# A change to a kernel

A Trainium2 kernel in raw Bass. Each change is traced through the code before it is run; then its result is given, and at the end why.

## The inputs

From the reference program:

~~~python
D_MODEL = 1024
BATCH = 1
SEQ = 512
DEPTH = 2
HEAD_DIM = 64
N_Q_HEADS = 12
N_KV_HEADS_A = 4
N_MEM_HEADS = 4
N_MEM = 256
MIX_WIDTH = (N_Q_HEADS + N_MEM_HEADS) * HEAD_DIM
W_IN_A = (N_Q_HEADS + 2 * N_KV_HEADS_A + N_MEM_HEADS) * HEAD_DIM
W_IN_B = (3 * N_Q_HEADS + N_MEM_HEADS) * HEAD_DIM
WINDOW = 128
BLOCK = 128
GRID_W = 64
NA_ROWS_MAX = 8
NA_COLS = 16
D_FF = -(-8 * D_MODEL // (3 * 256)) * 256
N_LAYERS_A = (DEPTH + 1) // 2
N_LAYERS_B = DEPTH // 2
EPS = 1e-6
NEG_INF = -1e30
N_META = 16
D_CONV = 512
CONV_A_WIDTH = 3
DN_HEADS = 4
DN_HEAD_DIM = 128
DN_DIM = DN_HEADS * DN_HEAD_DIM
DN_CONV_WIDTH = 4
DN_CHUNK = 64
D_MIX = D_CONV + DN_DIM
IN_DIM = 3 * D_CONV + 4 * DN_DIM + 2 * DN_HEADS
SWA_HEADS = 16
SWA_KV_HEADS = 4
SWA_HEAD_DIM = 64
SWA_WINDOW = 128
SWA_BLOCK = 128
D_FF_2 = 2816
FFN_CONV_WIDTH = 3
N_EVEN = (DEPTH + 1) // 2
N_ODD = DEPTH // 2
_drawn_inputs = setup_inputs
def setup_inputs(seed=0):
    out = dict(first_inputs(seed))
    for name, value in second_inputs(seed + 1).items():
        if name != "x":
            out[name + "_2"] = value
    return out
def setup_inputs(seed=0):
    import zlib
    import numpy as np
    out = dict(_drawn_inputs(seed))
    spreads = {}
    factors = {'norm_mix': 3.776,
     'norm_mem': 8.0,
     'sink_a': 78.351,
     'dn_norm_w_2': 3.446,
     'swa_q_norm_w_2': 8.0,
     'swa_k_norm_w_2': 8.0,
     'swa_sinks_2': 8.0}
    for name, (base, spread) in spreads.items():
        noise = np.random.default_rng([zlib.crc32(name.encode()), seed]).standard_normal(out[name].shape)
        drawn = base * np.exp(spread * noise) if base else spread * noise
        out[name] = __import__('jax').numpy.asarray(drawn.astype(out[name].dtype))
    for name, factor in factors.items():
        out[name] = (out[name] * factor).astype(out[name].dtype)
    return out
~~~

## The kernel

This version passes the check below. Parts that the changes do not touch are left out, as marked.

~~~python
import math
from contextlib import ExitStack, contextmanager
import concourse.bass as bass
from concourse import mybir
P = 128
D = 1024
DT = D // P
META = 16
SEQ = 512
TOK = META + SEQ
HALF = TOK // 2
MEM = 256
HD = 64
FF_T = 2816 // P
FF_G = 2
FF_J = FF_T // FF_G
UP, DOWN = DT, FF_J
EPS = 1e-6
NEG = -1e30
RING = 2
BANK = 512
KEY_STEP = P + META
# ... lines 23 to 30 left out
DN_H = 4
# ... lines 32 to 38 left out
    def __init__(self, kind, slab0, pair0, tile0, tn0, ffn0, col0, val0, h, blk=None, pre=None, post=None, to=None,
                 nf=None, nv=None, nt=None, blocks=None, bias=None, sink=None, qt=None, kt=None, group=None, y=None,
                 layer=None, conv=None, y2=None, what=None, n=None):
        self.kind, self.blk, self.layer = kind, blk, layer
        self.slab0, self.pair0 = slab0, pair0
        self.tile0, self.tn0, self.ffn0, self.col0, self.val0 = tile0, tn0, ffn0, col0, val0
        self.h, self.to, self.pre, self.post = h, to, pre, post
        self.nf, self.nv = nf, nv
        self.nt, self.blocks, self.bias, self.sink = nt, blocks, bias, sink
        self.qt, self.kt, self.group, self.y = qt, kt, group, y
        self.conv, self.y2, self.what, self.n = conv, y2, what, n
# ... lines 50 to 55 left out
    def __init__(self, n, sq0, gain, blk, dual=False):
        self.n, self.sq0, self.gain, self.blk, self.dual = n, sq0, gain, blk, dual
def plan():
# ... lines 59 to 62 left out
    def slabs(n, size):
        kinds.extend([size] * n)
        c["slab"] += n
    def add(kind, **kw):
        kw.setdefault("h", side[0])
        out.append(Stage(kind, **{k + "0": v for k, v in c.items()}, **kw))
        return out[-1]
    def norm(gain, blk, dual=False):
# ... lines 71 to 82 left out
    def tail(gain, blk, layer, conv, following, mixed=False, woven=False):
# ... lines 84 to 91 left out
        for _ in range(FF_G):
# ... lines 93 to 99 left out
    a_blocks = [dict(q=META + P * b, nq=P, keys=[(META + P * max(b - 1, 0), P * (min(b + 1, 3) - max(b - 1, 0) + 1))],
                     chunks=[(P * i, P, max(b - 1, 0) + i) for i in range(min(b + 1, 3) - max(b - 1, 0) + 1)],
                     bias=P if b == 0 else 0) for b in range(4)]
    n_blocks = [dict(q=META, nq=P, keys=[(META, EDGE)], chunks=[(SHIFT, P, 0), (0, SHIFT, 3)], bias=BAND)]
    for b in (1, 2):
        n_blocks.append(dict(q=META + P * b, nq=P, keys=[(META + P * b - SHIFT, BAND)],
                             chunks=[(0, P, b - 1), (P, P, b)], bias=0))
    n_blocks.append(dict(q=META + P * 3, nq=P, keys=[(TOK - EDGE, EDGE)], chunks=[(0, P, 2), (P, SHIFT, 4)],
                         bias=BAND + EDGE))
# ... lines 109 to 112 left out
    for b in range(1, 4):
        s_blocks.append(dict(q=META + P * b, nq=P, keys=[(KEY_STEP * (b - 1), P + KEY_STEP)],
                             chunks=[(0, P, b - 1), (KEY_STEP, P, b), (P, META, 4)], bias="band"))
# ... lines 116 to 125 left out
    slabs(2 * 2, UP)
    att(nt=6, blocks=n_blocks, bias="rpb", sink=None, qt=0, kt=6, group=1, y=0, layer=1)
    out[-1].by_cols = out[-1].woven = True
# ... lines 129 to 140 stand in the diff
    out[-1].queries = ()
    c["tn"] += 4
# ... lines 143 to 149 left out
CHUNKS = [(0, META)] + [(META + P * b, P) for b in range(4)]
def levels_of(c):
    return [s for s in range(1, LEVELS) if (1 << s) < CHUNKS[c][1]]
def delta_steps():
    tail = dict(pe=["vks", "kt", "vn", "o", "s"], dve=["res", "kd", "s1", "s"], act=["vn", "o"], pool=["ke", "qe"])
    at, seen = {}, {}
# ... lines 156 to 167 stand in the diff
        for s in levels_of(c):
            last = s == levels_of(c)[-1]
# ... lines 170 to 176 left out
def build(nc, d):
# ... lines 178 to 182 left out
    with ctx:
        def sb(name, shape, dt=f32):
            return ctx.enter_context(nc.sbuf_tensor(name, shape, dt))
        def sem(name):
            return ctx.enter_context(nc.semaphore(name))
        x = sb("x", [P, DT, TOK])
        raw = sb("raw", [P, RING, DOWN * P])
        w_hi = sb("w_hi", [P, RING, DOWN * P], f32r)
        w_lo = sb("w_lo", [P, RING, DOWN * P], f32r)
        cst = sb("cst", [P, d["consts"].shape[1]])
        ident, ones, halves, tri = (cst[:, i * P:(i + 1) * P] for i in range(4))
# ... lines 194 to 206 left out
        dn_gain, q_gain, k_gain, eps_col = (vec[:, o + 60 + i:o + 61 + i] for i in range(4))
# ... lines 208 to 232 left out
        small = region("small", 13664)
        h_at, wide_at = [0, WIDE], [2 * DT * TOK, 0]
        h_hi, h_lo, act_hi, act_lo, qk, val, y_sb = [], [], [], [], [], [], []
# ... lines 236 to 258 left out
        qkv = big("qkv", [P, 12, TOK], f32, even_at)
        zed = big("zed", [P, DN_H, TOK])
        conv_y = big("conv_y", [P, 4, TOK])
        bias_sb = small("bias_sb", [P, 2, 2, BAND + 2 * EDGE], f32, 0)
        y_gap = small("y_gap", [P, 2, SEQ], f32r)
        for e in range(2):
            tiles = [y_gap if t is None else t for t in yw_hi[e]]
# ... lines 266 to 280 left out
        normed_o = small("normed_o", [P, 2, TOK])
# ... lines 282 to 287 left out
        four = [P, DN_H, P]
# ... lines 289 to 292 left out
        z_m = small("z_m", sides)
        a_ts, a_offs, x_ms, x_ts = ([small(f"{n}{e}", sides) for e in range(2)] for n in ("a_t", "a_off", "x_m", "x_t"))
        x_fulls = [small(f"x_full{e}", four) for e in range(2)]
# ... lines 296 to 301 stand in the diff
        first_level, first_level_t, side_ident = level_mask[LEVELS - 2:]
        ba = sb("ba", [P, 5, 8])
# ... lines 304 to 311 left out
        ps = ctx.enter_context(nc.psum_tensor("ps", [P, 8 * BANK], f32))
        def bank(k):
            return ps[:, k * BANK:(k + 1) * BANK]
        def chunks(blk):
            return {0: [(0, 0, MEM)], 1: [(0, META, SEQ)], 2: [(0, 0, HALF), (BANK, HALF, HALF)],
                    3: [(0, META - 4, HALF - 6), (BANK, META + HALF - 10, HALF - 6)]}[blk]
        def acc(s, blk):
            v = ps[:, s * 2 * BANK:(s + 1) * 2 * BANK]
            if blk >= 2:
                return v.rearrange("p (c n) -> p c n", c=2)[:, :, 0:chunks(blk)[0][2]]
            return v[:, 0:chunks(blk)[0][2]]
        def halves_of(t, blk):
            return t.rearrange("p (c n) -> p c n", c=2) if blk >= 2 else t
# ... lines 325 to 330 left out
        def span(blk):
            return slice(chunks(blk)[0][1], chunks(blk)[-1][1] + chunks(blk)[-1][2])
# ... lines 333 to 338 stand in the diff
            return (ym_hi[st.h], ym_lo[st.h]) if st.mixed else (h_hi[st.h], h_lo[st.h])
        def columns(a, k, t0, n):
# ... lines 341 to 364 left out
        hi_done, lo_done, pe_done = sem("hi_done"), sem("lo_done"), sem("pe_done")
        acc_free = [sem(f"acc_free{s}") for s in range(RING)]
# ... lines 367 to 381 left out
        ba_done, ba_dve, ba_act, gate_made = sem("ba_done"), sem("ba_dve"), sem("ba_act"), sem("gate_made")
        ba_kept, ba_turned = sem("ba_kept"), sem("ba_turned")
        tn_sq, tn_ms, tn_rt, tn_r, tn_out = (sem(n) for n in ("tn_sq", "tn_ms", "tn_rt", "tn_r", "tn_out"))
        head_step, head_ready, head_hi, head_lo, gated_hi, gated_lo = (
            sem(n) for n in ("head_step", "head_ready", "head_hi", "head_lo", "gated_hi", "gated_lo"))
        d_sem = {(part, engine): sem(f"{part}_{engine}") for part in ("pre", "levels", "tail")
                 for engine in ("pe", "dve", "act", "pool")}
# ... lines 389 to 396 left out
        PIECES = 6
# ... lines 398 to 402 left out
        class Chunk:
            def __init__(self, c):
                self.c, (self.t0, self.n) = c, CHUNKS[c]
                self.tok = slice(self.t0, self.t0 + self.n)
                self.levels = levels_of(c)
                self.a_t, self.x_m, self.x_t = a_ts[c % 2], x_ms[c % 2], x_ts[c % 2]
                self.a_off, self.x_full = a_offs[c % 2], x_fulls[c % 2]
                self.sides = [slice(0, SIDE), slice(SIDE, P)] if self.n > SIDE else [slice(0, self.n)]
                self.w = min(self.n, SIDE)
                self.inverse = self.x_full if self.n > SIDE else self.x_t
                self.sq1 = (slice(0, self.n), slice(None), slice(0, self.w))
                self.qk_t, self.erow = qk_ts[c % 3], erows[c % 3]
                self.elast = elasts[:, c % 3, :]
                self.sq4 = (slice(0, self.n), slice(None), slice(0, self.n))
            def after(self, engine, part, maker, name):
                engine.wait_ge(d_sem[part, maker], dn_at[part, maker, self.c, name])
        def rounds():
            for r in range(-1, len(CHUNKS) + 1):
                for i in range(PIECES):
                    mid = Chunk(r) if 0 <= r < len(CHUNKS) else None
                    here = mid if mid and i < len(mid.levels) else None
# ... lines 424 to 429 stand in the diff
                nb = len(st.blocks)
                self.b, self.slot, self.tile_slot = pos % nb, pos % 2, pos // nb
# ... lines 432 to 502 left out
            def stream(upto):
                nonlocal at
                upto = min(upto, n_slabs)
                while at < upto:
                    size = kinds[at]
                    end = at
                    while end < upto and kinds[end] == size:
                        end += 2
                    src, first, q0 = d["slabs8" if size == UP else "slabs11"], seen[size], at // 2
                    with sp.Fori(0, (end - at) // 2) as i:
                        for s in range(RING):
                            load_slabs(i + q0, s, size, src, 2 * i + first + s)
                    seen[size] += end - at
                    at = end
# ... lines 517 to 560 left out
        def _(pool):
            def split_lo(q, s, size, parts=(0, 1)):
                for n, (a, b) in enumerate(((0, size // 2), (size // 2, size))):
                    if n not in parts:
                        continue
                    pool.wait_ge(hi_done, 2 * (2 * q + s) + n + 1)
                    nc.gpsimd.tensor_tensor(w_lo[:, s, a * P:b * P], raw[:, s, a * P:b * P],
                                            w_hi[:, s, a * P:b * P].bitcast(f32), ALU.subtract).then_inc(lo_done, 1)
            at = 0
            def streamed(upto):
                nonlocal at
                at = upto
            def stream(upto):
                nonlocal at
                upto = min(upto, n_slabs)
                while at < upto:
                    size, end = kinds[at], at
                    while end < upto and kinds[end] == size:
                        end += 2
                    q0 = at // 2
                    with pool.Fori(0, (end - at) // 2) as i:
                        for s in range(RING):
                            split_lo(i + q0, s, size)
                    at = end
# ... lines 585 to 693 left out
            def attend(st, nxt, nv):
# ... lines 695 to 741 left out
                tile(st.nt, prepare(nxt) if nxt else None, 0)
                for b in range(nb - 3, nb):
# ... lines 744 to 766 stand in the diff
                            here.after(pool, "pre", "act", "at")
                            if here.c:
                                past = Chunk(here.c - 1)
                                past.after(pool, "levels", "pe", ("z", past.levels[-1]))
                        elif i >= 2:
                            here.after(pool, "levels", "pe", ("z", s - 2))
                        if 1 << s < SIDE:
                            over_heads(a_lv[0:n, s % 2, :, 0:w], here.a_t[here.sq1],
                                       all_heads(level_mask[s - 1], n, w), ALU.mult, "levels")
                    if new and i == 2:
                        new.after(pool, "pre", "act", "e")
                        over_heads(em_t[new.sq4], e_m[new.sq4], all_heads(tri, new.n, new.n), ALU.mult, "pre")
                    if mid and i == 4:
                        k = mid
                        if old:
                            old.after(pool, "tail", "pe", "o")
                        over_heads(k_era[:, :, 0:k.n], qkv[:, 4:8, k.tok], k.erow[:, :, 0:k.n], ALU.mult, "tail")
                        over_heads(q_era[:, :, 0:k.n], qkv[:, 0:4, k.tok], k.erow[:, :, 0:k.n], ALU.mult, "tail")
                    if new and i == 5:
                        n, w = new.n, new.w
                        new.after(pool, "pre", "dve", "m")
                        unit = all_heads(side_ident, n, w)
                        over_heads(new.x_m[new.sq1], unit, new.x_m[new.sq1], ALU.subtract, "pre")
                        new.after(pool, "pre", "act", "at")
                        over_heads(new.x_t[new.sq1], new.a_t[new.sq1], all_heads(first_level_t, n, w),
                                   ALU.mult, "pre")
                        new.after(pool, "pre", "pool", "first")
# ... lines 794 to 806 stand in the diff
                    if not woven_rest(st):
                        attend_woven(st)
# ... lines 809 to 814 left out
        def _(act):
            def split_hi(q, s, size=UP, parts=(0, 1)):
                if isinstance(q, int) and 2 * q + s >= n_slabs:
                    return
                act.wait_ge(raw_full[s], 16 * q + 16)
                if not (isinstance(q, int) and q == 0):
                    act.wait_ge(pe_done, 2 * q + s - 1)
                for n, (a, b) in enumerate(((0, size // 2), (size // 2, size))):
                    if n in parts:
                        nc.scalar.activation(w_hi[:, s, a * P:b * P], raw[:, s, a * P:b * P], ACT.Copy)\
                            .then_inc(hi_done, 1)
# ... lines 826 to 1074 left out
            def even(st):
# ... lines 1076 to 1101 left out
                for j in range(8):
                    s = j % 2
                    nc.scalar.activation(sq[:, s, :], qkv[:, j, :], ACT.Square).then_inc(tn_sq, 1)
                    split_hi(q0 + 9 + j // 2, s)
                    act.wait_ge(tn_ms, st.tn0 + j + 1)
                    if j >= 2:
                        act.wait_ge(tn_out, st.tn0 + j - 1)
                    nc.scalar.activation(halves_of(root[:, s, :], 2), acc(3, 2), ACT.Ln, bias=eps_col)\
                        .then_inc(tn_rt, 1)
                    act.wait_ge(tn_rt, st.tn0 + j + 1)
# ... lines 1112 to 1120 stand in the diff
                def pair(i):
                    j = 2 * i + st.tn0
                    for s in range(RING):
                        act.wait_ge(acc_free[s], i + q0 + 1)
                        nc.scalar.activation(head_sq[:, s, :], qk[st.h][:, HEAD_TILES[2 * i + s], :], ACT.Square)\
                            .then_inc(tn_sq, 1)
# ... lines 1127 to 1138 left out
            def tile_norm(st):
                buf, segs, scale = tn_segments(st)
                done = st.tn0
                for start, n, _ in segs:
                    def body(i):
# ... lines 1144 to 1146 left out
                        for s in range(RING):
# ... lines 1148 to 1151 left out
                            nc.scalar.activation(halves_of(root[:, s, :], 2), acc(2 + s, 2), ACT.Ln, scale=scale,
                                                 bias=eps_col).then_inc(tn_rt, 1)
                        for s in range(RING):
                            act.wait_ge(tn_rt, 2 * i + s + done + 1)
                            nc.scalar.activation(root[:, s, :], root[:, s, :], ACT.Exp, scale=-0.5).then_inc(tn_r, 1)
                        for s in range(RING):
                            act.wait_ge(head_ready, 2 * i + s + 1)
                            nc.scalar.activation(h_hi[st.h][:, 4 + 2 * i + s, :], normed_o[:, s, :], ACT.Copy)\
                                .then_inc(head_hi, 1)
# ... lines 1161 to 1167 stand in the diff
                def level(k, s):
                    k.after(act, "levels", "pe", ("z", s))
                    p = slice(0, k.n) if 1 << s < SIDE else slice(SIDE, P)
                    nc.scalar.activation(z_m[p, :, 0:k.w], quad(4, k.w)[p], ACT.Copy).then_inc(d_sem["levels", "act"], 1)
# ... lines 1172 to 1175 left out
                                .then_inc(d_sem["levels", "act"], 1)
                def tail(k, i):
                    done = d_sem["tail", "act"]
# ... lines 1179 to 1184 left out
                def pre(k, i):
                    n, done = k.n, d_sem["pre", "act"]
# ... lines 1187 to 1194 left out
                    if i == 4:
                        k.after(act, "pre", "pe", "at")
                        for p in k.sides:
                            nc.scalar.activation(k.a_t[p, :, 0:k.w], quad(0, n)[p, :, p], ACT.Copy).then_inc(done, 1)
# ... lines 1199 to 1201 left out
                    if i == 5:
                        if k.c + 1 < len(CHUNKS):
# ... lines 1204 to 1216 stand in the diff
                elif st.kind == "proj":
                    first_pair(st)
# ... lines 1219 to 1229 left out
                elif st.kind == "even":
                    even(st)
# ... lines 1232 to 1238 stand in the diff
                pe.wait_ge(lo_done, 2 * (2 * q + s) + 1)
                if not isinstance(q, int) or q >= 1:
                    pe.wait_ge(acc_free[s], q)
            def second_half(q, s):
                pe.wait_ge(lo_done, 2 * (2 * q + s) + 2)
# ... lines 1244 to 1291 left out
            def many(q0, n, blk, hi, lo, **kw):
                with pe.Fori(0, n) as i:
                    for s in range(RING):
                        slab(i + q0, s, blk, hi, lo, **kw)
# ... lines 1296 to 1531 left out
            def even(st):
# ... lines 1533 to 1543 left out
                for j in range(8):
                    slab(q0 + 8 + j // 2, j % 2, 2, hi, lo)
                    pe.wait_ge(tn_sq, st.tn0 + j + 1)
# ... lines 1547 to 1549 left out
                    last.then_inc(tn_ms, 1)
                    if j == 0:
                        pe.wait_ge(ba_kept, 1)
                        for c, (t0, n) in enumerate(CHUNKS):
# ... lines 1554 to 1560 stand in the diff
                for _, n, _ in segs:
                    with pe.Fori(0, n // 2) as i:
                        for s in range(RING):
                            pe.wait_ge(tn_sq, 2 * i + s + done + 1)
                            for po, to, m in chunks(2):
                                last = nc.tensor.matmul(ps[:, (4 + 2 * s) * BANK + po:(4 + 2 * s) * BANK + po + m],
                                                        ones, sq[:, s, to:to + m], start=True, stop=True)
# ... lines 1568 to 1573 stand in the diff
                    return last
                def turn(out, src, n):
                    for h in range(DN_H):
                        last = nc.tensor.transpose(out[:, h, :], src(h), ident[0:n, 0:n])
                    return last
                def on_sides(k, out, lhs, rhs):
                    for h in range(DN_H):
                        for p in k.sides:
                            last = nc.tensor.matmul(out[p, h, :], lhs[p, h, 0:k.w], rhs[p, h, 0:k.w],
                                                    start=True, stop=True)
                    return last.then_inc(d_sem["levels", "pe"], 1)
                def first_product(k, s):
                    if 1 << s == SIDE:
                        k.after(pe, "pre", "act", "off")
                        k.after(pe, "levels", "dve", ("x", s - 1))
                        heads(quad(4, SIDE)[SIDE:P], lambda h: k.a_off[0:SIDE, h, :], lambda h: k.x_m[0:SIDE, h, :])\
                            .then_inc(d_sem["levels", "pe"], 1)
                        return
                    k.after(pe, "levels", "pool", ("am", s))
                    if s == k.levels[0]:
                        k.after(pe, "pre", "pool", "xm")
                        if k.c:
                            past = Chunk(k.c - 1)
                            past.after(pe, "levels", "dve", ("xt", past.levels[-1]))
# ... lines 1598 to 1600 left out
                def second_products(k, s):
# ... lines 1602 to 1606 left out
                    if 1 << s == SIDE:
                        heads(quad(6, SIDE)[0:SIDE], lambda h: z_m[SIDE:P, h, :], lambda h: k.x_t[SIDE:P, h, :])\
# ... lines 1609 to 1615 stand in the diff
                    if i == 0:
                        k.after(pe, "tail", "pool", "qe")
                        pe.wait_ge(gate_made, 5)
# ... lines 1619 to 1631 stand in the diff
                        k.after(pe, "levels", "dve", ("xt", k.levels[-1]))
                        if n > SIDE:
                            k.after(pe, "levels", "act", ("d", k.levels[-1]))
                        heads(quad(7, P)[0:n], lambda h: k.inverse[0:n, h, 0:n], lambda h: res[0:n, h, :]).then_inc(done, 1)
                    if i == 3:
                        k.after(pe, "tail", "act", "vn")
                        for h in range(DN_H):
                            nc.tensor.matmul(quad(3, n)[:, h, :], state[:, h, :], q_era[:, h, 0:n], start=True, stop=False)
# ... lines 1640 to 1646 stand in the diff
                    n, done = k.n, d_sem["pre", "pe"]
                    if i == 0:
# ... lines 1649 to 1651 left out
                        heads(quad(0, n), lambda h: gb[0:n, h, :], lambda h: tri[0:n, 0:n]).then_inc(done, 1)
# ... lines 1653 to 1662 left out
                    if i == 3:
                        k.after(pe, "pre", "dve", "a")
# ... lines 1665 to 1671 stand in the diff
                        tail(old, i)
                    if here:
# ... lines 1674 to 1679 stand in the diff
                elif st.kind == "proj":
                    proj(st)
                elif st.kind == "att":
                    if not woven_rest(st):
# ... lines 1684 to 1694 stand in the diff
                    ffn(st)
                elif st.kind == "even":
# ... lines 1697 to 1702 left out
        def _(dve):
# ... lines 1704 to 1714 left out
            def wait(sem_, value):
                settle()
                dve.wait_ge(sem_, value)
            def stt(*a, **kw):
                settle()
                busy[0] = True
                return nc.vector.scalar_tensor_tensor(*a, **kw)
            def tt(*a, **kw):
                settle()
                busy[0] = True
                return nc.vector.tensor_tensor(*a, **kw)
# ... lines 1726 to 1749 left out
            def ended(q, s):
                wait(pe_done, 2 * q + s + 1)
# ... lines 1752 to 1838 left out
                    tile = HEAD_TILES[2 * i + s] if st.what == "qk" else 2 * i + s
# ... lines 1840 to 1882 left out
                        return bias_sb[:, p.tile_slot, h, c["bias"]:c["bias"] + p.n]
# ... lines 1884 to 1975 left out
                def add(m, i, s):
                    ended(i + q0, s)
                    xm = halves_of(x[:, m, span(blk)], blk)
                    tt(xm, xm, acc(s, blk), ALU.add).then_inc(acc_free[s], 1)
# ... lines 1980 to 2036 left out
            def even(st):
# ... lines 2038 to 2083 left out
                for j in range(4):
# ... lines 2085 to 2092 left out
                    tt(halves_of(padded[:, 0, 3:3 + TOK], 2), halves_of(prod[:, :], 2), acc(1, 2), ALU.mult)\
                        .then_inc(acc_free[1], 1)
# ... lines 2095 to 2097 left out
                wait(ba_act, 4)
                stt(dn_s[:, 3, :, :], dn_s[:, 0, :, :], 0.0, dn_s[:, 3, :, :], ALU.max, ALU.add)
                ts(dn_s[:, 1, :, :], dn_s[:, 1, :, :], 1.0, None, ALU.add)
# ... lines 2101 to 2110 stand in the diff
                for start, n, gain in segs:
                    def body(i):
                        for s in range(RING):
                            j = 2 * i + s + done
                            wait(tn_r, j + 1)
# ... lines 2116 to 2120 left out
                            if counted(2 * i + s - 1):
                                wait(head_lo, 2 * i + s - 1)
                            stt(normed_o[:, s, :], tile, gain, root[:, s, :], ALU.mult, ALU.mult)\
                                .then_inc(tn_out, 1)
# ... lines 2125 to 2127 left out
                        peeled(loop, n // 2, body)
                    else:
# ... lines 2130 to 2136 stand in the diff
                    return m[0:n, 0:n].unsqueeze(1).to_broadcast([n, DN_H, n])
                def after(k, part, maker, name):
                    settle()
                    k.after(dve, part, maker, name)
                def level(k, s):
# ... lines 2142 to 2148 stand in the diff
                    else:
                        tt(k.x_t[k.sq1], k.x_t[k.sq1], quad(6, k.w)[0:n], ALU.subtract).then_inc(done, 1)
                def tail(k, i):
                    n, done = k.n, d_sem["tail", "dve"]
                    if i == 0:
# ... lines 2154 to 2159 stand in the diff
                    if i == 4:
                        after(k, "tail", "pe", "o")
                        tt(state[:, :, :], state[:, :, :], per_token(k.erow[:, :, n - 1], P), ALU.mult).then_inc(done, 1)
                    if i == 5:
                        after(k, "tail", "pe", "s")
                        tt(state[:, :, :], state[:, :, :], quad(2, P), ALU.add).then_inc(done, 1)
                def pre(k, i):
                    n, done = k.n, d_sem["pre", "dve"]
# ... lines 2168 to 2172 left out
                    if i == 2:
# ... lines 2174 to 2177 left out
                        for p in k.sides:
                            pairs = first_level[p, 0:k.w].unsqueeze(1).to_broadcast([p.stop - p.start, DN_H, k.w])
                            tt(k.x_m[p, :, 0:k.w], a_m[p, :, p], pairs, ALU.mult).then_inc(done, 1)
                    if i == 4:
                        after(k, "pre", "pe", "kq")
                        after(k, "pre", "pool", "em")
                        tt(k.qk_t[k.sq4], quad(1, n)[0:n], em_t[k.sq4], ALU.mult).then_inc(done, 1)
                wait(loaded, 16 * N_LOADS + 16)
                fill(state[:, :, :], 0.0).then_inc(gate_made, 1)
# ... lines 2187 to 2199 stand in the diff
                elif st.kind == "proj":
                    proj(st)
# ... lines 2202 to 2208 left out
                elif st.kind == "even":
                    even(st)
# ... lines 2211 to 2217 stand in the diff
    zero = lambda ok: np.where(ok, 0.0, NEG)
    parts = []
# ... lines 2220 to 2225 left out
    parts = [p == c, np.ones((P, P)), p // HD == c // HD, p <= c]
# ... lines 2227 to 2241 left out
def kernel(x, mem, norm_mix, norm_ffn, norm_mem, norm_final, w_in_a, sink_a, w_in_b, rpb_b, w_mem_kv, w_out,
# ... lines 2243 to 2257 left out
        both = np.stack([gate, val], 1).reshape(FF_G, 2 * FF_J, P, DT * P)
# ... lines 2259 to 2265 left out
    def tail(w_o, up, down):
        eight.append(slabs_of(w_o))
        both, dn = ffn_slabs(up, down)
# ... lines 2269 to 2316 left out
~~~

## The check

Each version is built for the chip and then run in the instruction-level simulator with its race detector on. The run must end, and the outputs must be finite and agree with the reference within bounds. A version can fail by a data race, a semaphore race, a deadlock, NaN or inf, wrong values, a read of memory that it has not written, or a refusal by the build. The simulator fills memory that was never written with NaN and refuses most reads of bytes that still belong to an earlier tile.

## Change 1, to the kernel above

~~~diff
--- before.py
+++ after.py
@@ -129,12 +129,12 @@
     slabs(2 * 4, UP)
     tail(4, 1, 1, False, (6, 2, True), woven=True)
     add("even", pre=norms[-1], what="l2")
-    slabs(28, UP)
+    slabs(24, UP)
     c["col"] += 1
     c["tn"] += 8
     add("delta", pre=norms[-1])
-    add("tn", what="head", n=4)
-    c["tn"] += 4
+    slabs(4, UP)
+    c["tn"] += len(CHUNKS)
     tail(7, 2, 0, True, (8, 2))
     proj(4, 2, 2)
     out[-1].what = "qk"
@@ -156,12 +156,13 @@
     def count(part, engine, c, name):
         seen[part, engine] = seen.get((part, engine), 0) + 1
         at[part, engine, c, name] = seen[part, engine]
+    ends = dict(pe=["vks", "vn", "o"], dve=["res"], act=["vn", "o"], pool=["ke", "qe"])
     for c, (_, n) in enumerate(CHUNKS):
         two = n > SIDE
         pre = dict(pe=["rows", "dcol", "kk", "kq", "at"], dve=["dcol", "d", "dlast", "a1", "a"] + (["m0", "m", "qk"] if two else ["m", "qk"]),
                    act=["gb", "erow", "elast", "abs", "e"] + (["at0", "at", "off"] if two else ["at"]),
                    pool=["em", "xm", "first", "xt"])
-        for part, engines in (("pre", pre), ("tail", tail)):
+        for part, engines in (("pre", pre), ("tail", tail if c + 1 < len(CHUNKS) else ends)):
             for engine, names in engines.items():
                 for name in names:
                     count(part, engine, c, name)
@@ -296,6 +297,7 @@
         qk_ts, erows = ([small(f"{n}{e}", four) for e in range(3)] for n in ("qk_t", "erow"))
         a_lv = small("a_lv", [P, 2, DN_H, SIDE])
         neg_ident = small("neg_ident", [P, P])
+        o_sq = small("o_sq", four)
         dn_cst = small("dn_cst", [P, d["dn_consts"].shape[1]], f32, 12416)
         res, v_new = big("res", four, f32, even_at + 20 * TOK), big("v_new", four)
         level_mask = [dn_cst[:, i * SIDE:(i + 1) * SIDE] for i in range(LEVELS + 1)]
@@ -333,6 +335,9 @@
         def quad(k, n):
             return ps[:, k * BANK:k * BANK + DN_H * n].rearrange("p (h n) -> p h n", h=DN_H)
         split_acc = acc(2, 2)
+        gate_acc = ps[:, :].rearrange("p (c n) -> p c n", c=2)[:, :, 3 * BANK:3 * BANK + HALF]
+        def quad_xx(n):
+            return ps[:, 4 * BANK + BANK // 2:4 * BANK + BANK // 2 + DN_H * n].rearrange("p (h n) -> p h n", h=DN_H)
         def outputs(st):
             if st.woven:
                 return yw_hi[st.h], yw_lo[st.h]
@@ -424,6 +429,13 @@
                     old = Chunk(r - 1) if r >= 1 else None
                     new = Chunk(r + 1) if r + 1 < len(CHUNKS) else None
                     yield here, mid, old, new, i
+        def parts():
+            for e, (here, mid, old, new, i) in enumerate(rounds()):
+                r = e // PIECES - 1
+                yield here, mid, old, new, i, e, Chunk(r - 2) if r >= 2 else None
+        GATE_PARTS, GATE_SPLITS = 12, {3: (1, 0, 0), 4: (1, 0, 1), 6: (1, 1, 0), 7: (1, 1, 1), 9: (2, 0, 0),
+                                       10: (2, 0, 1), 12: (2, 1, 0), 13: (2, 1, 1)}
+        LAST = Chunk(len(CHUNKS) - 1)
         class Pair:
             def __init__(self, st, g, pos):
                 self.st, self.g, self.pos = st, g, pos
@@ -744,23 +756,24 @@
                     y_lo(st.nt - 1, b)
             def gated_split(st, m):
                 for s in range(RING):
-                    pool.wait_ge(acc_free[s], st.slab0 // 2)
+                    pool.wait_ge(acc_free[s], st.slab0 // 2 + 2)
                 nc.gpsimd.tensor_copy(h_hi[st.h][:, m, :], conv_y[:, m, :]).then_inc(gated_hi, 1)
                 pool.wait_ge(gated_hi, m + 1)
                 nc.gpsimd.tensor_tensor(h_lo[st.h][:, m, :], conv_y[:, m, :], h_hi[st.h][:, m, :].bitcast(f32),
                                         ALU.subtract).then_inc(gated_lo, 1)
-            def head_split(st):
-                for j in range(4):
-                    pool.wait_ge(head_hi, j + 1)
-                    nc.gpsimd.tensor_tensor(h_lo[st.h][:, 4 + j, :], normed_o[:, j % 2, :],
-                                            h_hi[st.h][:, 4 + j, :].bitcast(f32), ALU.subtract).then_inc(head_lo, 1)
+            def head_split(st, k):
+                pool.wait_ge(head_hi, k.c + 1)
+                nc.gpsimd.tensor_tensor(h_lo[st.h][:, 4:8, k.tok], qkv[:, 8:12, k.tok],
+                                        h_hi[st.h][:, 4:8, k.tok].bitcast(f32), ALU.subtract).then_inc(head_lo, 1)
             def delta(st):
+                for s in range(RING):
+                    split_lo(st.slab0 // 2, s, UP)
                 pool.wait_ge(loaded, 16 * N_LOADS + 16)
                 def over_heads(out, a, b, op, part):
                     nc.gpsimd.tensor_tensor(out, a, b, op).then_inc(d_sem[part, "pool"], 1)
                 def all_heads(m, n, w):
                     return m[0:n, 0:w].unsqueeze(1).to_broadcast([n, DN_H, w])
-                for here, mid, old, new, i in rounds():
+                for here, mid, old, new, i, e, past_o in parts():
                     if here:
                         s, n, w = here.levels[i], here.n, here.w
                         if i == 0:
@@ -794,13 +807,17 @@
                         over_heads(new.x_t[new.sq1], unit, new.x_t[new.sq1], ALU.subtract, "pre")
                     if mid and mid.c and i == 3:
                         gated_split(st, mid.c - 1)
-                stream(st.slab0 + 2)
+                    if e in GATE_SPLITS:
+                        pair, s, part = GATE_SPLITS[e]
+                        split_lo(st.slab0 // 2 + pair, s, UP, (part,))
+                    if past_o and i == 5:
+                        head_split(st, past_o)
+                head_split(st, LAST)
+                streamed(st.slab0 + 6)
             for n, st in enumerate(stages):
                 if st.kind == "delta":
                     stream(st.slab0)
                     delta(st)
-                if st.kind == "tn" and st.what == "head":
-                    head_split(st)
                 if st.kind == "proj":
                     stream(st.slab0 + st.nf + st.nv)
                 if st.kind == "att" and st.woven:
@@ -1112,9 +1129,6 @@
                     nc.scalar.activation(root[:, s, :], root[:, s, :], ACT.Exp, scale=-0.5).then_inc(tn_r, 1)
                     if j == 0:
                         gates()
-                for i in (13, 14):
-                    for s in range(RING):
-                        split_hi(q0 + i, s)
             def heads_norm(st):
                 _, _, scale = tn_segments(st)
                 q0 = st.slab0 // 2
@@ -1161,7 +1175,21 @@
                     act.wait_ge(d_sem["tail", "act"], dn_at["tail", "act", len(CHUNKS) - 1, "o"])
                     peeled(act.Fori, n // 2, body)
                     done += n
-            def delta():
+            def delta(st):
+                def square_o(k):
+                    k.after(act, "tail", "act", "o")
+                    if k.c:
+                        act.wait_ge(tn_out, st.tn0 + k.c)
+                    nc.scalar.activation(o_sq[:, :, 0:k.n], qkv[:, 8:12, k.tok], ACT.Square).then_inc(tn_sq, 1)
+                def root_o(k):
+                    act.wait_ge(tn_ms, st.tn0 + k.c + 1)
+                    nc.scalar.activation(o_sq[:, :, 0:k.n], quad(5, k.n), ACT.Ln, scale=1.0 / P, bias=eps_col)\
+                        .then_inc(tn_rt, 1)
+                    act.wait_ge(tn_rt, st.tn0 + k.c + 1)
+                    nc.scalar.activation(o_sq[:, :, 0:k.n], o_sq[:, :, 0:k.n], ACT.Exp, scale=-0.5).then_inc(tn_r, 1)
+                def head_round(k):
+                    act.wait_ge(tn_out, st.tn0 + k.c + 1)
+                    nc.scalar.activation(h_hi[st.h][:, 4:8, k.tok], qkv[:, 8:12, k.tok], ACT.Copy).then_inc(head_hi, 1)
                 def spread_gate(k):
                     nc.scalar.activation(gb[0:k.n, :, :], gate[:, k.c, :][0:k.n].unsqueeze(2).to_broadcast([k.n, DN_H, P]),
                                          ACT.Copy).then_inc(d_sem["pre", "act"], 1)
@@ -1204,13 +1232,25 @@
                             spread_gate(Chunk(k.c + 1))
                 act.wait_ge(gate_made, 1)
                 spread_gate(Chunk(0))
-                for here, _, old, new, i in rounds():
+                for here, _, old, new, i, e, past_o in parts():
                     if here:
                         level(here, here.levels[i])
                     if old:
                         tail(old, i)
                     if new:
                         pre(new, i)
+                    if e in GATE_SPLITS:
+                        pair, s, part = GATE_SPLITS[e]
+                        split_hi(st.slab0 // 2 + pair, s, UP, (part,))
+                    if past_o and i == 0:
+                        square_o(past_o)
+                    if past_o and i == 2:
+                        root_o(past_o)
+                    if past_o and i == 4:
+                        head_round(past_o)
+                square_o(LAST)
+                root_o(LAST)
+                head_round(LAST)
             for st in stages:
                 if st.kind == "memkv":
                     memkv(st)
@@ -1232,7 +1272,7 @@
                 elif st.kind == "tn":
                     tile_norm(st)
                 elif st.kind == "delta":
-                    delta()
+                    delta(st)
         @block.tensor
         def _(pe):
             def begin(q, s):
@@ -1554,7 +1594,6 @@
                             last = nc.tensor.matmul(bank(4)[0:n, 8 * c:8 * c + 8], sq_sum_f[0:16, t0:t0 + n], ba_fold[:, :],
                                                     start=True, stop=True)
                         last.then_inc(ba_turned, 1)
-                many(q0 + 12, 2, 2, hi, lo)
             def tile_norm(st):
                 buf, segs, _ = tn_segments(st)
                 done = st.tn0
@@ -1568,6 +1607,41 @@
                             last.then_inc(tn_ms, 1)
                     done += n
             def delta(st):
+                def gate_part(t):
+                    m, part = divmod(t, 3)
+                    q, s = st.slab0 // 2 + m // 2, m % 2
+                    if part == 0:
+                        begin(q, s)
+                        pe.wait_ge(acc_free[1 - s], q + s)
+                    for k in range(3 * part, min(3 * part + 3, DT)):
+                        if k == DT // 2:
+                            second_half(q, s)
+                        for w, a in ((w_hi, h_hi[st.h]), (w_hi, h_lo[st.h]), (w_lo, h_hi[st.h])):
+                            for c, (_, to, n) in enumerate(chunks(2)):
+                                last = nc.tensor.matmul(gate_acc[:, c, :], w[:, s, k * P:(k + 1) * P], a[:, k, to:to + n],
+                                                        start=(k == 0 and w is w_hi and a is h_hi[st.h]),
+                                                        stop=(k == DT - 1 and w is w_lo))
+                    if part == 2:
+                        last.then_inc(pe_done, 1)
+                def out_part(s, tiles):
+                    q = st.slab0 // 2 + 2
+                    if tiles[0] == 0:
+                        begin(q, s)
+                        pe.wait_ge(gated_lo, 4)
+                    if tiles[-1] == DT - 1:
+                        second_half(q, s)
+                        pe.wait_ge(head_lo, len(CHUNKS))
+                    for k in tiles:
+                        for w, a in ((w_hi, h_hi[st.h]), (w_hi, h_lo[st.h]), (w_lo, h_hi[st.h])):
+                            for c, (_, to, n) in enumerate(chunks(2)):
+                                last = nc.tensor.matmul(acc(s, 2)[:, c, :], w[:, s, k * P:(k + 1) * P], a[:, k, to:to + n],
+                                                        start=(k == 0 and w is w_hi and a is h_hi[st.h]),
+                                                        stop=(k == DT - 1 and w is w_lo))
+                    if tiles[-1] == DT - 1:
+                        last.then_inc(pe_done, 1)
+                def mean_o(k):
+                    pe.wait_ge(tn_sq, st.tn0 + k.c + 1)
+                    nc.tensor.matmul(quad(5, k.n), ones, o_sq[:, :, 0:k.n], start=True, stop=True).then_inc(tn_ms, 1)
                 def heads(out, lhs, rhs):
                     for h in range(DN_H):
                         last = nc.tensor.matmul(out[:, h, :], lhs(h), rhs(h), start=True, stop=True)
@@ -1609,7 +1683,7 @@
                             .then_inc(d_sem["levels", "pe"], 1)
                         return
                     if s != k.levels[-1]:
-                        on_sides(k, quad(5, k.w), k.x_t, z_m)
+                        on_sides(k, quad_xx(k.w), k.x_t, z_m)
                     on_sides(k, quad(6, k.w), z_m, k.x_t)
                 def tail(k, i):
                     n, done = k.n, d_sem["tail", "pe"]
@@ -1619,13 +1693,16 @@
                         if k.c:
                             Chunk(k.c - 1).after(pe, "tail", "dve", "s")
                             Chunk(k.c - 1).after(pe, "tail", "act", "o")
+                        else:
+                            for s in range(RING):
+                                pe.wait_ge(acc_free[s], st.slab0 // 2 + 2)
                         for h in range(DN_H):
                             nc.tensor.matmul(quad(3, P)[0:n, h, :], k_era[:, h, 0:n], state[:, h, :],
                                              start=True, stop=False)
                             last = nc.tensor.matmul(quad(3, P)[0:n, h, :], qkv[:, 8 + h, k.tok], neg_ident[:, :],
                                                     start=False, stop=True)
                         last.then_inc(done, 1)
-                    if i == 1:
+                    if i == 1 and k.c < LAST.c:
                         turn(quad(2, P)[0:n], lambda h: qkv[:, 4 + h, k.tok], P).then_inc(done, 1)
                     if i == 2:
                         k.after(pe, "tail", "dve", "res")
@@ -1640,7 +1717,7 @@
                             last = nc.tensor.matmul(quad(3, n)[:, h, :], v_new[0:n, h, :], k.qk_t[0:n, h, 0:n],
                                                     start=False, stop=True)
                         last.then_inc(done, 1)
-                    if i == 4:
+                    if i == 4 and k.c < LAST.c:
                         k.after(pe, "tail", "dve", "kd")
                         heads(quad(2, P), lambda h: k_dec[0:n, h, :], lambda h: v_new[0:n, h, :]).then_inc(done, 1)
                 def pre(k, i):
@@ -1665,7 +1742,9 @@
                         turn(quad(0, n)[0:n], lambda h: a_m[0:n, h, 0:n], n).then_inc(done, 1)
                 for s in range(RING):
                     pe.wait_ge(acc_free[s], st.slab0 // 2)
-                for here, _, old, new, i in rounds():
+                for here, _, old, new, i, e, past_o in parts():
+                    if e < GATE_PARTS:
+                        gate_part(e)
                     if here:
                         first_product(here, here.levels[i])
                     if old:
@@ -1674,6 +1753,18 @@
                         second_products(here, here.levels[i])
                     if new:
                         pre(new, i)
+                    if past_o and i == 1:
+                        mean_o(past_o)
+                    if old and old.c == LAST.c and i == 2:
+                        LAST.after(pe, "pre", "dve", "qk")
+                        LAST.after(pe, "pre", "act", "off")
+                        out_part(0, range(0, 2))
+                out_part(0, range(2, 4))
+                mean_o(LAST)
+                LAST.after(pe, "tail", "act", "o")
+                out_part(1, range(0, 4))
+                for s in range(RING):
+                    out_part(s, range(4, DT))
             for st in stages:
                 if st.kind == "memkv":
                     memkv(st)
@@ -1684,11 +1775,10 @@
                         attend(st)
                 elif st.kind == "out" and st.woven:
                     many(st.slab0 // 2 + 1, DT // 2 - 1, st.blk, *outputs(st))
+                elif st.kind == "out" and st.y2:
+                    many(st.slab0 // 2 + 1, DT // 2 - 1, st.blk, *outputs(st))
                 elif st.kind == "out":
-                    if st.y2:
-                        pe.wait_ge(gated_lo, 4)
-                        pe.wait_ge(head_lo, 4)
-                    else:
+                    if True:
                         pe.wait_ge(y_lo_ready, st.pair0)
                     many(st.slab0 // 2, DT // 2, st.blk, *outputs(st))
                 elif st.kind == "ffn":
@@ -2101,10 +2191,6 @@
                 stt(gate[:, :, :], dn_s[:, 3, :, :], -1.0, ea[:, :].unsqueeze(1).to_broadcast([P, 5, DN_H]),
                     ALU.mult, ALU.mult).then_inc(gate_made, 1)
                 recip(beta[:, :, :], dn_s[:, 1, :, :])
-                for j in range(4):
-                    ended(q0 + 12 + j // 2, j % 2)
-                    v = halves_of(conv_y[:, j, :], 2)
-                    tt(v, v, acc(j % 2, 2), ALU.mult).then_inc(acc_free[j % 2], 1)
             def tile_norm(st):
                 buf, segs, _ = tn_segments(st)
                 done = st.tn0
@@ -2130,7 +2216,16 @@
                         with loop(0, n // 2) as i:
                             body(i)
                     done += n
-            def delta():
+            def delta(st):
+                def gate_tile(m):
+                    ended(st.slab0 // 2 + m // 2, m % 2)
+                    v = halves_of(conv_y[:, m, :], 2)
+                    tt(v, v, gate_acc, ALU.mult).then_inc(acc_free[m % 2], 1)
+                def norm_o(k):
+                    wait(tn_r, st.tn0 + k.c + 1)
+                    o = qkv[:, 8:12, k.tok]
+                    stt(o, o, dn_gain, o_sq[:, :, 0:k.n], ALU.mult, ALU.mult)
+                    tt(o, o, zed[:, :, k.tok], ALU.mult).then_inc(tn_out, 1)
                 def per_token(v, m):
                     return v.unsqueeze(2).to_broadcast([v.shape[0], DN_H, m])
                 def all_heads(m, n):
@@ -2142,7 +2237,7 @@
                     n, done = k.n, d_sem["levels", "dve"]
                     if s != k.levels[-1]:
                         after(k, "levels", "pe", ("xx", s))
-                        tt(k.x_m[k.sq1], k.x_m[k.sq1], quad(5, k.w)[0:n], ALU.subtract).then_inc(done, 1)
+                        tt(k.x_m[k.sq1], k.x_m[k.sq1], quad_xx(k.w)[0:n], ALU.subtract).then_inc(done, 1)
                     after(k, "levels", "pe", ("xz", s))
                     if 1 << s == SIDE:
                         ts(k.x_full[0:SIDE, :, SIDE:P], quad(6, SIDE)[0:SIDE], -1.0, None, ALU.mult).then_inc(done, 1)
@@ -2154,6 +2249,8 @@
                         after(k, "tail", "pe", "vks")
                         tt(res[0:n, :, :], quad(3, P)[0:n], per_token(beta[:, k.c, :][0:n], P), ALU.mult)\
                             .then_inc(done, 1)
+                    if k.c == LAST.c:
+                        return
                     if i == 2:
                         after(k, "tail", "pe", "kt")
                         tt(k_dec[0:n, :, :], quad(2, P)[0:n], per_token(k.elast[0:n, :], P), ALU.mult).then_inc(done, 1)
@@ -2187,13 +2284,18 @@
                 ts(neg_ident[:, :], ident, -1.0, None, ALU.mult).then_inc(gate_made, 1)
                 for e in range(2):
                     fill(x_fulls[e][SIDE:P, :, 0:SIDE], 0.0).then_inc(gate_made, 1)
-                for here, _, old, new, i in rounds():
+                for here, _, old, new, i, e, past_o in parts():
                     if here:
                         level(here, here.levels[i])
                     if old:
                         tail(old, i)
                     if new:
                         pre(new, i)
+                    if e < GATE_PARTS and e % 3 == 2:
+                        gate_tile(e // 3)
+                    if past_o and i == 3:
+                        norm_o(past_o)
+                norm_o(LAST)
             for n, st in enumerate(stages):
                 if st.kind == "memkv":
                     memkv(st)
@@ -2211,7 +2313,7 @@
                 elif st.kind == "tn":
                     tile_norm(st)
                 elif st.kind == "delta":
-                    delta()
+                    delta(st)
 def constants():
     import numpy as np
     p, c = np.arange(P)[:, None], np.arange(P)[None, :]
~~~

### Trace

1. The hunks in order.
   - Plan: `even` shrinks from 28 to 24 slabs. `delta` owns 4 slabs and 5 `tn` counts; the `tn` head stage goes.
   - `delta_steps`: the last chunk's tail uses `ends`.
   - New tile `o_sq`; new views `gate_acc` and `quad_xx`; `parts()`, `GATE_SPLITS`, `LAST`.
   - Pool: new threshold in `gated_split`, per-chunk `head_split`, `split_lo` inside delta.
   - Act: the late splits of pairs q0+13 and q0+14 leave `even`; `square_o`, `root_o`, `head_round` and splits enter delta.
   - PE: `gate_part`, `out_part`, `mean_o`; `quad_xx` replaces `quad(5)`; last-chunk tail steps are skipped.
   - DVE: `gate_tile`, `norm_o`, an early return in `tail`.

2. Slab numbering, with q = `st.slab0 // 2` of delta. It equals even's q0+12. Act's `split_hi(q0 + 9 + j // 2, s)` for j=6,7 converts pair q0+12, so pair 0 of delta is rounded in even. Before, even reached q0+14, which was then delta's `slab0 // 2`, so the lookahead keeps its distance. Pool opens delta with `split_lo` of pair 0, and `streamed(st.slab0 + 6)` skips the six slabs handled by hand. PE's out stage starts at its pair 1, because `out_part` has done its pair 0. The counts agree.

3. Does a split wait for a product issued after it? `GATE_SPLITS[3]` is pair 1, s=0. Act waits `pe_done >= 2*(q+1)-1`, the end of gate tile 0, which PE finishes at e=2. Pair 1, s=1 at e=6 needs tile 1 (e=5). Pair 2 at e=9 needs tile 2 (e=8), and at e=12 needs tile 3 (e=11). PE's tile 2 begins at e=6 and needs the low half made at e=3; its second half falls in e=7 and needs the one from e=4. Pool follows Act's `hi_done` in the same order. No cycle appears.

4. Gate accumulator. `gate_acc` takes columns 1536..1799 of each 2048-column half: banks 3 and 7, 264 columns each. All four tiles share it. Tile 1 waits `acc_free[0] >= q+1`, tile 2 waits `acc_free[1] >= q+1`, and DVE increments those in `gate_tile` after e=2 and e=5. DVE's wait is on `pe_done`, raised by part 2. The first tail is chunk 0 at e=12, and its new `else` waits both `acc_free` for q+2 before touching bank 3. `quad(7)` follows it on PE, so tail use is closed. The bank used by `dcol` is left out.

5. What held banks 3 and 7 before tile 0? Bank 3 was `acc(1, 2)`, drained by DVE under `acc_free[1]`, which `begin` and its companion line cover. Bank 7 was the second half of `acc(3, 2)`, which Act reads in even: `activation(halves_of(root...), acc(3, 2), ACT.Ln...)`, last at j=7. After the j=7 mean, PE waits only for `acc_free[0]`, `acc_free[1]` at q and `lo_done` of pair 0, s=0, whose high part Act made at j=6. So is the last Ln before the first gate product? `acc_free[1]` comes from DVE's even loop, and whether DVE waits for `tn_r` of j=7 before draining the last slab lies in the left-out lines 2085 to 2092 or 2095 to 2097. The Trainium skill says that TensorE writing and ScalarE reading one bank × quadrant at once collide. The printed lines neither close this nor prove it open; it remains a risk.

6. `quad_xx` occupies columns 256..511 of bank 4 (4×64), beside `quad(4, 64)` in 0..255. PE writes it in `second_products`, which consumes `z_m`, so Act has already read `quad(4)`. The next z product overwrites bank 4 while DVE could still read `quad_xx`. At the half-size step `first_product` waits DVE's ("x", s-1). For the other steps the corresponding wait is left out, but the product uses the `x_m` or `x_t` being updated. Across chunks, `past.after(pe, "levels", "dve", ("xt", ...))` follows every x update. Nothing printed opens a conflict.

7. Norm chain, n=16 for chunk 0 and 128 after. `square_o` at round c+2, i=0 raises `tn_sq`; `mean_o` at i=1 writes bank 5, at most 512 columns; `root_o` at i=2 reads it, waits `tn_rt`, then applies Exp; `norm_o` at i=3 waits `tn_r`; `head_round` at i=4 waits `tn_out`; Pool at i=5 waits `head_hi`. Chunks 0..3 run inside the rounds (r=2..5) and `LAST` after. Each counter gains 5, matching `c["tn"] += len(CHUNKS)`. The single `o_sq` is rewritten only after `wait_ge(tn_out, st.tn0 + k.c)`. The in-place pair in `norm_o` passes through `settle()` between its two ops, which the same-engine read needs.

8. Does the head write spoil an operand of the gate products? `gate_part` reads `h_hi[st.h]` tiles 0..7 until e=11. `gated_split` first writes at e=15 after `acc_free >= q+2`, thus after DVE drained tiles that PE had finished. `head_round` writes tiles 4..7 from r=2, behind chunk 0's `o`, which lies behind PE's same wait. Closed.

9. Last chunk counts. `ends` drops `kt`, `s` (PE) and `kd`, `s1`, `s` (DVE). PE guards i=1 and i=4 with `k.c < LAST.c`; DVE returns after `res`. Printed readers of the dropped names use `k.c - 1` or a guarded branch. The lookups stay valid.

10. `out_part`. For s=0 it uses banks 0 and 1 at r=5, i=2, after LAST's DVE `qk` and Act `off`, the final readers of those pre banks, with no `new` left. For s=1 it uses banks 2 and 3 after Act's `o`; bank 2's last reader, chunk 3's `s`, was awaited in LAST's tail at i=0. `gated_lo` 4 and `head_lo` 5 are both produced. `pe_done` rises for s=0, then s=1, in slab order. The accumulation starts only at k=0 in each bank and shares no bank with `mean_o(LAST)` in bank 5.

11. Space: `o_sq` adds 4×128 words before the fixed `dn_cst` at 12416. Hidden tiles keep the cursor from being formed. Every use is f32 in SBUF, legal for Act, PE and DVE, and Act writes it before PE's first read.

12. Weighing: counts, reuse and end conditions close on printed lines. The riskiest new access is the first bank 7 write by `gate_part(0)` against even's last Ln, covered only through DVE's `acc_free` order. A pass is the likelier forecast; a failure would most plausibly be a PSUM bank race there.

Verdict before the run: it passes the check (chance of passing: 64 in 100).

### Result

The version failed with a data race.

~~~text
PsumBankConflict: PSUM bank conflict (core 0): Activation READ(ps) and the earlier PE WRITE(ps) both use PSUM bank 7, partitions 0-31, and nothing orders them: the earlier instruction is PE instruction #6998 and engine Activation is only synchronized with PE instructions through #6994.
Prior Instruction I-10659 :  PE Matmult out=[dt.float32@ps_set+3584:[[4096, 128], [1, 264]]] in=[dt.float32r@h_lo1_70_set+264:[[4224, 128], [1, 264]], dt.float32r@w_hi_set:[[2816, 128], [1, 128]]] start_tensor_calc=False stop_tensor_calc=False tile_size=(128, 128) tile_position=(0, 0) 
Current Instruction I-4328 : ACT Activation wait:S[tn_out]>=6 out=[dt.float32@root_112_set+528:[[1056, 128], [1, 528]]] in=[dt.float32@ps_set+3072:[[4096, 128], [512, 2], [1, 264]], dt.float32@vec_set+275:[[276, 128], [1, 1]], 1, 0] func=ActivationFunctionType.Ln  update:S[tn_rt]++1
~~~

## Trying a fix

Step 5 found this. Activation's `Ln` waiting `tn_out` >= 6, with output `root+528`, is even's j=7; PE #6998 is `gate_part(0)`'s write at 3584, bank 7. Synchronization stops at #6994. PE must first see `tn_rt` reach `st.tn0`, which counts even's eight `Ln` reads.

~~~diff
--- before.py
+++ after.py
@@ -1743,4 +1743,5 @@
                 for s in range(RING):
                     pe.wait_ge(acc_free[s], st.slab0 // 2)
+                pe.wait_ge(tn_rt, st.tn0)
                 for here, _, old, new, i, e, past_o in parts():
                     if e < GATE_PARTS:
~~~

Delta's `st.tn0` includes even's 8 counts, so the wait passes only after the j=7 `Ln` has read banks 6 and 7. That `Ln` needs only products PE issued earlier, so no cycle forms. Later `tn_rt` increments follow `mean_o`, issued after the wait. The left-out `dcol` bank, the placement of `o_sq` and the sharing of bank 4 could still hide a second fault. Chance of passing: 82 in 100.

The patched version passed the check.

The run confirms that Act's j=7 `Ln` read was the only unordered access that the check reports; the patched version was not run on a chip. The patch cures the fault. It takes away the overlap of the `Ln` with `gate_part(0)`, which was the fault itself. The forecast's doubts about the `dcol` bank, the place of `o_sq` and the sharing of bank 4 rested partly on left-out lines, and the check found no fault there.

## Why change 1 failed

The deciding rule comes from the Trainium skill's PSUM page: a TensorE write and a ScalarE read of one bank × quadrant at the same time collide.

Before the change the gate products went through `many(q0 + 12, 2, 2, hi, lo)` to `acc(0, 2)` and `acc(1, 2)`, banks 0 to 3. PE then entered delta only after `acc_free` for them, raised by DVE in its gate loop. Whether DVE normalises the last tile before that loop lies in left-out lines, so the order of the old version is inferred from its pass.

On a chip, an overlap raises error 1004 and gives wrong root values.

The trace in hindsight. Step 5 had the right pair and listed the PE waits correctly. The error is in the weighing: it left the order open, and step 12 then called the access "covered only through DVE's `acc_free` order", so an assumed order stood in for a line. For bank 7, step 12's claim that reuse closes on printed lines is false as well.

Up to the counts that PE awaits before `gate_part(0)`, `acc_free[0]` and `acc_free[1]` count the drains of banks 0 to 3. In PE's even loop `slab(q0 + 8 + j // 2, j % 2, 2, hi, lo)` comes before the `tn_sq` wait and the mean, so the slab's `pe_done` does not need Act's `Ln` of that tile. DVE's drains in that loop are partly left out, but the message shows that no wait there orders the `Ln` before the gate product. No PE wait printed between the j=7 mean and `gate_part(0)` names `tn_rt` or `tn_r`; the patched version adds that wait. An access whose only possible order lies in left-out lines should have lowered the forecast.

To carry over. When an accumulator is moved to other PSUM banks, list the last reader and the last writer of each new bank on every other engine and find the wait that covers each; a free-count for the old banks covers such an access only where the counted increment is itself ordered after it.
